# Rank-count matmuls moved from the head-transpose PSUM bank to spare columns of the logits bank, with the Scalar engine's mixing and router loop reordered

A Trainium2 kernel in raw Bass, reviewed for correctness before it was run.

## The reference

~~~python
import math
import jax, jax.numpy as jnp
from jax import lax
import numpy as np
D_MODEL = 1024
BATCH = 1
SEQ = 1024
DEPTH = 1
MEM_LEN = 256
CONV_CH = D_MODEL // 4
CONV_K = 3
DIFF_HEADS = 4
DIFF_QK_DIM = D_MODEL // 16
DIFF_V_DIM = 2 * DIFF_QK_DIM
MEM_HEADS = 4
MEM_HEAD_DIM = D_MODEL // 16
DIFF_QK_TOTAL = DIFF_HEADS * 2 * DIFF_QK_DIM
DIFF_V_TOTAL = DIFF_HEADS * DIFF_V_DIM
MEM_TOTAL = MEM_HEADS * MEM_HEAD_DIM
IN_WIDTH = 3 * CONV_CH + 2 * DIFF_QK_TOTAL + DIFF_V_TOTAL + MEM_TOTAL
MIX_WIDTH = CONV_CH + DIFF_V_TOTAL + MEM_TOTAL
IN_SPLITS = (CONV_CH, 2 * CONV_CH, 3 * CONV_CH,
             3 * CONV_CH + DIFF_QK_TOTAL,
             3 * CONV_CH + 2 * DIFF_QK_TOTAL,
             3 * CONV_CH + 2 * DIFF_QK_TOTAL + DIFF_V_TOTAL)
N_BUCKETS = 32
MAX_DISTANCE = 128
Q_BLOCK = 128
N_EXPERTS = 32
TOP_K = 4
D_EXPERT = D_MODEL
SWIGLU_ALPHA = 1.702
SWIGLU_LIMIT = 7.0
EXPERT_BLOCK = 128
EPS = 1e-5
NEG = -1e30
kernel_name = "hymba_conv_diffattn_mem_moe_block"
def rmsnorm(x, g):
    xf = x.astype(jnp.float32)
    y = xf * lax.rsqrt(jnp.mean(xf * xf, axis=-1, keepdims=True) + EPS)
    return (y * g.astype(jnp.float32)).astype(x.dtype)
def causal_short_conv(u, w):
    rhs = w[:, None, :].astype(u.dtype)
    return lax.conv_general_dilated(
        u, rhs, window_strides=(1,), padding=[(CONV_K - 1, 0)],
        dimension_numbers=("NWC", "WIO", "NWC"), feature_group_count=u.shape[-1])
def t5_bucket(n):
    max_exact = N_BUCKETS // 2
    nf = jnp.maximum(n, 1).astype(jnp.float32)
    large = max_exact + (jnp.log(nf / max_exact) / math.log(MAX_DISTANCE / max_exact)
                         * (N_BUCKETS - max_exact)).astype(jnp.int32)
    large = jnp.minimum(large, N_BUCKETS - 1)
    return jnp.where(n < max_exact, n, large)
def diff_attention(q, k, v, lam, rel_bias):
    S = q.shape[1]
    scale = DIFF_QK_DIM ** -0.5
    outs = []
    for i in range(S // Q_BLOCK):
        q0 = i * Q_BLOCK
        kv_len = q0 + Q_BLOCK
        qb = q[:, q0:kv_len]
        kb = k[:, :kv_len]
        vb = v[:, :kv_len]
        s = jnp.einsum("bqhcd,bkhcd->bhcqk", qb, kb).astype(jnp.float32) * scale
        q_pos = q0 + jnp.arange(Q_BLOCK, dtype=jnp.int32)
        k_pos = jnp.arange(kv_len, dtype=jnp.int32)
        dist = q_pos[:, None] - k_pos[None, :]
        bias = jnp.transpose(rel_bias[t5_bucket(jnp.maximum(dist, 0))], (2, 0, 1)).astype(jnp.float32)
        s = jnp.where((dist >= 0)[None, None, None], s + bias[None, :, None], NEG)
        p = jax.nn.softmax(s, axis=-1)
        p_diff = p[:, :, 0] - lam * p[:, :, 1]
        outs.append(jnp.einsum("bhqk,bkhd->bqhd", p_diff.astype(vb.dtype), vb))
    return jnp.concatenate(outs, axis=1)
def memory_attention(qm, mem_h, w_mem_kv):
    B, M, _ = mem_h.shape
    kv = mem_h @ w_mem_kv
    km, vm = jnp.split(kv, 2, axis=-1)
    km = km.reshape(B, M, MEM_HEADS, MEM_HEAD_DIM)
    vm = vm.reshape(B, M, MEM_HEADS, MEM_HEAD_DIM)
    s = jnp.einsum("bshd,bmhd->bhsm", qm, km).astype(jnp.float32) * (MEM_HEAD_DIM ** -0.5)
    p = jax.nn.softmax(s, axis=-1)
    return jnp.einsum("bhsm,bmhd->bshd", p.astype(vm.dtype), vm)
def moe_ffn(h, router_w, router_b, w_gate_up, b_gate_up, w_down, b_down):
    T, D = h.shape
    logits = (h @ router_w).astype(jnp.float32) + router_b.astype(jnp.float32)
    top_logit, top_idx = lax.top_k(logits, TOP_K)
    gates = jax.nn.softmax(top_logit, axis=-1)
    n_slots = T * TOP_K
    flat_e = top_idx.reshape(-1).astype(jnp.int32)
    flat_tok = jnp.repeat(jnp.arange(T, dtype=jnp.int32), TOP_K)
    flat_g = gates.reshape(-1)
    order = jnp.argsort(flat_e)
    sorted_e = flat_e[order]
    counts = jnp.bincount(flat_e, length=N_EXPERTS).astype(jnp.int32)
    padded = (counts + EXPERT_BLOCK - 1) // EXPERT_BLOCK * EXPERT_BLOCK
    start = jnp.cumsum(counts) - counts
    pad_end = jnp.cumsum(padded)
    pad_start = pad_end - padded
    dest = pad_start[sorted_e] + jnp.arange(n_slots, dtype=jnp.int32) - start[sorted_e]
    n_blocks = -(-n_slots // EXPERT_BLOCK) + N_EXPERTS
    n_pad = n_blocks * EXPERT_BLOCK
    tok_buf = jnp.full((n_pad,), T, jnp.int32).at[dest].set(flat_tok[order])
    gate_buf = jnp.zeros((n_pad,), jnp.float32).at[dest].set(flat_g[order])
    block_e = jnp.searchsorted(pad_end, jnp.arange(n_blocks, dtype=jnp.int32) * EXPERT_BLOCK, side="right")
    block_e = jnp.minimum(block_e, N_EXPERTS - 1).astype(jnp.int32)
    h_pad = jnp.concatenate([h, jnp.zeros((1, D), h.dtype)], axis=0)
    def expert_block(args):
        tok, g, e = args
        xb = h_pad[tok]
        gu = xb @ w_gate_up[e] + b_gate_up[e]
        gate, up = jnp.split(gu, 2, axis=-1)
        gate = jnp.minimum(gate, SWIGLU_LIMIT)
        up = jnp.clip(up, -SWIGLU_LIMIT, SWIGLU_LIMIT)
        act = (up + 1.0) * (gate * jax.nn.sigmoid(SWIGLU_ALPHA * gate))
        y = act @ w_down[e] + b_down[e]
        return y * g[:, None].astype(y.dtype)
    yb = lax.map(expert_block, (tok_buf.reshape(n_blocks, EXPERT_BLOCK),
                                gate_buf.reshape(n_blocks, EXPERT_BLOCK), block_e))
    out = jax.ops.segment_sum(yb.reshape(n_pad, D), tok_buf, num_segments=T + 1)
    return out[:T]
def setup_inputs(seed: int = 0) -> dict:
    key = jax.random.key(seed)
    ks = jax.random.split(key, 20)
    f32 = jnp.float32
    L, D = DEPTH, D_MODEL
    nrm = lambda k, shape, s: jax.random.normal(k, shape, f32) * s
    gain = lambda k, shape: 1.0 + 0.01 * jax.random.normal(k, shape, f32)
    return {
        "x": jax.random.normal(ks[0], (BATCH, SEQ, D), f32),
        "mem": jax.random.normal(ks[1], (BATCH, MEM_LEN, D), f32),
        "rel_bias": nrm(ks[2], (N_BUCKETS, DIFF_HEADS), 0.5),
        "attn_norm_g": gain(ks[3], (L, D)),
        "w_mix_in": nrm(ks[4], (L, D, IN_WIDTH), D ** -0.5),
        "conv_w": nrm(ks[5], (L, CONV_K, CONV_CH), CONV_K ** -0.5),
        "lambda_qk": nrm(ks[6], (L, 4, DIFF_QK_DIM), 0.1),
        "diff_subln_g": gain(ks[7], (L, DIFF_V_DIM)),
        "mem_norm_g": gain(ks[8], (L, D)),
        "w_mem_kv": nrm(ks[9], (L, D, 2 * MEM_TOTAL), D ** -0.5),
        "w_mix_out": nrm(ks[10], (L, MIX_WIDTH, D), MIX_WIDTH ** -0.5),
        "ffn_norm_g": gain(ks[11], (L, D)),
        "router_w": nrm(ks[12], (L, D, N_EXPERTS), D ** -0.5),
        "router_b": nrm(ks[13], (L, N_EXPERTS), 0.01),
        "w_gate_up": nrm(ks[14], (L, N_EXPERTS, D, 2 * D_EXPERT), D ** -0.5),
        "b_gate_up": nrm(ks[15], (L, N_EXPERTS, 2 * D_EXPERT), 0.01),
        "w_down": nrm(ks[16], (L, N_EXPERTS, D_EXPERT, D), D_EXPERT ** -0.5),
        "b_down": nrm(ks[17], (L, N_EXPERTS, D), 0.01),
        "final_norm_g": gain(ks[18], (D,)),
    }
def reference(x, mem, rel_bias, attn_norm_g, w_mix_in, conv_w, lambda_qk, diff_subln_g,
              mem_norm_g, w_mem_kv, w_mix_out, ffn_norm_g, router_w, router_b,
              w_gate_up, b_gate_up, w_down, b_down, final_norm_g):
    B, S, D = x.shape
    for l in range(DEPTH):
        lam_init = 0.8 - 0.6 * math.exp(-0.3 * l)
        h = rmsnorm(x, attn_norm_g[l])
        proj = h @ w_mix_in[l]
        u, g_b, g_c, q, k, v, qm = jnp.split(proj, IN_SPLITS, axis=-1)
        y_conv = g_b * causal_short_conv(g_c * u, conv_w[l])
        lq = lambda_qk[l].astype(jnp.float32)
        lam = jnp.exp(jnp.sum(lq[0] * lq[1])) - jnp.exp(jnp.sum(lq[2] * lq[3])) + lam_init
        q = q.reshape(B, S, DIFF_HEADS, 2, DIFF_QK_DIM)
        k = k.reshape(B, S, DIFF_HEADS, 2, DIFF_QK_DIM)
        v = v.reshape(B, S, DIFF_HEADS, DIFF_V_DIM)
        o = diff_attention(q, k, v, lam, rel_bias)
        o = rmsnorm(o, diff_subln_g[l]) * (1.0 - lam_init)
        y_diff = o.reshape(B, S, DIFF_V_TOTAL).astype(x.dtype)
        mem_h = rmsnorm(mem, mem_norm_g[l])
        y_mem = memory_attention(qm.reshape(B, S, MEM_HEADS, MEM_HEAD_DIM), mem_h, w_mem_kv[l])
        y_mem = y_mem.reshape(B, S, MEM_TOTAL)
        mix = jnp.concatenate([y_conv, y_diff, y_mem], axis=-1)
        x = x + mix @ w_mix_out[l]
        h = rmsnorm(x, ffn_norm_g[l]).reshape(B * S, D)
        x = x + moe_ffn(h, router_w[l], router_b[l], w_gate_up[l], b_gate_up[l],
                        w_down[l], b_down[l]).reshape(B, S, D)
    return rmsnorm(x, final_norm_g)
_drawn_inputs = setup_inputs
def setup_inputs(seed=0):
    import zlib
    import numpy as np
    out = dict(_drawn_inputs(seed))
    spreads = {}
    factors = {'diff_subln_g': 19.639,
     'mem_norm_g': 23.475,
     'b_gate_up': 34.859,
     'b_down': 118.953,
     'final_norm_g': 193.134,
     'ffn_norm_g': 5.739,
     'router_b': 19.197}
    for name, (base, spread) in spreads.items():
        noise = np.random.default_rng([zlib.crc32(name.encode()), seed]).standard_normal(out[name].shape)
        drawn = base * np.exp(spread * noise) if base else spread * noise
        out[name] = __import__('jax').numpy.asarray(drawn.astype(out[name].dtype))
    for name, factor in factors.items():
        out[name] = (out[name] * factor).astype(out[name].dtype)
    return out
~~~

## The kernel before

This version passed the check below.

Parts that the change does not touch are left out, as marked.

~~~python
import math
from contextlib import ExitStack
import numpy as np
import concourse.bass as bass
from concourse import mybir
f32 = mybir.dt.float32
bf16 = mybir.dt.bfloat16
i32 = mybir.dt.int32
u32 = mybir.dt.uint32
ALU = mybir.AluOpType
ACT = mybir.ActivationFunctionType
AX = mybir.AxisListType
P = 128
D = 1024
S = 1024
KD = D // P
NT = S // P
HALF = 512
MEM = 256
HEADS = 4
QK = 64
VD = 128
UW = 256
EXPERTS = 32
TOPK = 4
BUCKETS = 32
MAX_DISTANCE = 128
EPS = 1e-5
NEG = -1e30
LAM_INIT = 0.8 - 0.6 * math.exp(-0.3 * 0)
ALPHA = 1.702
LIMIT = 7.0
SCALE = QK ** -0.5
SLOTS = 12
PHASE1_SLOTS = 4
GU_UNITS = 8
DOWN_UNITS = 4
CAP = 384
BLOCKS = CAP // P
MAX_ITEMS = EXPERTS + S * TOPK // CAP
ENTRIES = MAX_ITEMS + 2
SIZES = [128, 160, 192, 224, 256, 320, 384]
LIST = EXPERTS * S
LIST_PAD = P
ROWS = S + P
LINE = S + P
# ... lines 47 to 54 left out
def hymba_kernel(nc, a, out):
    ctx = ExitStack()
    with ctx:
        def sb(name, shape, dt=f32):
            return ctx.enter_context(nc.sbuf_tensor(name, shape, dt))
        def sem(name):
            return ctx.enter_context(nc.semaphore(name))
        line_d = nc.dram_tensor("bias_line", (HEADS, LINE), f32, kind="Internal").ap()
        h_d = nc.dram_tensor("normed_rows", (ROWS, D), f32, kind="Internal").ap()
        acc_d = nc.dram_tensor("residual_rows", (ROWS, D), f32, kind="Internal").ap()
        list_d = nc.dram_tensor("expert_lists", (LIST + LIST_PAD, 2), f32, kind="Internal").ap()
# ... lines 66 to 169 left out
        ps = ctx.enter_context(nc.psum_tensor("ps", [P, 8, 512], f32))
# ... lines 171 to 243 left out
        NG = len(groups)
# ... lines 245 to 257 left out
        def _(sp):
# ... lines 259 to 306 left out
            for i in range(NT + 1):
                if i < NT:
                    if i >= 2:
                        sp.wait_ge(s["x2_out"], 16 * (i - 1))
                        sp.wait_ge(s["e_x2_sq"], i - 1)
                        sp.wait_ge(s["e_xn"], i - 1)
                    sp.dma_start(wk[:, i % 2, :], x_v[P * i:P * i + P, :]).then_inc(s_x[i % 2], 16)
                if i >= 1:
                    j = i - 1
                    sp.wait_ge(s["e_x2"], 2 * i)
                    sp.dma_start(acc_d[P * j:P * j + P, :], wk[:, j % 2, :]).then_inc(s["x2_out"], 16)
                    sp.wait_ge(s["e_xn"], i)
# ... lines 319 to 329 left out
            sp.wait_ge(s["e_mix"], 2 * NT)
            sp.wait_ge(s["e_oT"], NT)
            for u in range(SLOTS):
                sp.dma_start(slot(u), unit_source(0, u)).then_inc(s_w[u], 16)
            sp.wait_ge(s["tab_made"], 1)
            with sp.Fori(0, MAX_ITEMS) as k:
                here = sp.value_load(table[2:3, bass.ds(k + 2, 1)], min_val=0, max_val=CAP + 1)
                with sp.If(here > 0):
                    e = sp.value_load(table[0:1, bass.ds(k + 2, 1)], min_val=0, max_val=EXPERTS - 1)
                    for u in range(SLOTS):
                        if u < GU_UNITS:
                            sp.wait_ge(s["gate_ready"] if u % 2 == 0 else s["up_ready"], k * 8 + (2 * (u // 2) + 2))
                        else:
                            sp.wait_ge(s["down_ready"], k * 8 + (2 * (u - GU_UNITS) + 2))
# ... lines 344 to 360 left out
        def _(pool):
            pool.memset(ident[:, :], 0.0).then_inc(s["pool_chain"], 1)
            pool.wait_ge(s["pool_chain"], 1)
            pool.affine_select(out=ident[:, :], in_=ident[:, :], compare_op=ALU.not_equal, fill=1.0, base=0,
                               pattern=[[-1, P]], channel_multiplier=1).then_inc(s["ident_made"], 1)
            pool.memset(eps[:, :], EPS).then_inc(s["ident_made"], 1)
            pool.memset(blank[:, :, :], 0.0).then_inc(s["pool_chain"], 1)
            pool.memset(zeros, 0.0).then_inc(s["pool_chain"], 1)
# ... lines 369 to 376 left out
            pool.memset(rev[:, :], 0.0).then_inc(s["pool_chain"], 1)
            pool.memset(ones_b[:, :], 1.0).then_inc(s["pool_chain"], 1)
            pool.memset(line_neg[:, :], NEG).then_inc(s["pool_chain"], 1)
            pool.iota(iota_ei[:, :], pattern=[[1, EXPERTS]], base=0, channel_multiplier=0).then_inc(s["pool_chain"], 1)
            pool.iota(iota_pi[:, :], pattern=[[0, 1]], base=-1, channel_multiplier=1).then_inc(s["pool_chain"], 1)
            pool.iota(pay.bitcast(i32)[:, :, :, 0], pattern=[[P, NT], [0, TOPK]], base=0, channel_multiplier=1).then_inc(s["pool_chain"], 1)
            pool.wait_ge(s["pool_chain"], 10)
            pool.affine_select(out=rev[:, :], in_=rev[:, :], compare_op=ALU.not_equal, fill=1.0, base=1 - P,
# ... lines 385 to 391 left out
            for i in range(NT):
# ... lines 393 to 395 left out
                for c in range(TOPK):
                    pool.indirect_dma_start(
                        list_d[:, :], bass.IndirectOffsetOnAxis(ap=dest_i[:, i, c:c + 1], axis=0),
                        pay[:, i, c, :], None).then_inc(s["listed"], 16)
            pool.wait_ge(s["listed"], 16 * NT * TOPK)
            pool.wait_ge(s["xn_out0"], 16 * NT // 2)
            pool.wait_ge(s["xn_out1"], 16 * NT // 2)
# ... lines 403 to 461 left out
        def _(pe):
            def mm(o, l, r, first, last):
                return pe.matmul(o, l, r, start=first, stop=last)
            pe.wait_ge(s["ident_made"], 1)
# ... lines 466 to 477 left out
            for g in range(NG):
# ... lines 479 to 490 left out
                if g >= 8:
                    pe.wait_ge(s["proj_act"] if g % 2 == 0 else s["proj_dve"], g // 2 - 3)
                w = slot(u % PHASE1_SLOTS)
                bank = ps[:, g % 8, :]
# ... lines 495 to 510 left out
                elif kind == "km":
                    for n in range(2):
                        for k in range(KD):
                            last = mm(pair[:, n, :], w[:, k, P * n:P * n + P], memT[:, k, :], k == 0, k == KD - 1)
                else:
                    for n in range(2):
                        for k in range(KD):
                            last = mm(pair[:, n, :], memT[:, k, P * n:P * n + P], w[:, k, :], k == 0, k == KD - 1)
                last.then_inc(s["proj_done"], 1)
            pe.wait_ge(s["proj_act"], NG // 2)
            pe.wait_ge(s["proj_dve"], NG // 2)
            for i in range(NT + 2):
                if i < NT:
                    if i >= 2:
                        pe.wait_ge(s["ms_exp"], 4 * (i - 1))
                    for h in range(HEADS):
                        q = 64 * (h % 2)
                        last = mm(ps[:, 2 * (i % 2) + h % 2, MEM * (h // 2):MEM * (h // 2) + MEM],
                                  qmT[q:q + QK, h // 2, P * i:P * i + P], kmT[q:q + QK, h // 2, :], True, True)
                    last.then_inc(s["ms_done"], 1)
# ... lines 531 to 539 left out
                if i >= 2:
# ... lines 541 to 545 left out
                    for h in range(HEADS):
                        at = 2 * (h % 2) + h // 2
                        for m in range(2):
                            last = mm(ps[64 * (h % 2):64 * (h % 2) + 64, 6 + j % 2, P * (h // 2):P * (h // 2) + P],
                                      vm[:, m, QK * h:QK * h + QK],
                                      wk[:, 2 + j % 2, P * (2 * at + m):P * (2 * at + m) + P], m == 0, m == 1)
                    last.then_inc(s["ms_av"], 1)
            NU = NT * HEADS
# ... lines 554 to 557 left out
            for j in range(NU + 2):
                if j < NU:
                    i, h = divmod(j, HEADS)
                    kv = P * (i + 1)
                    for c in range(2):
                        if j >= 1:
                            pe.wait_ge(s["ds_read"], 2 * j - 1 + c)
                        for n in range(0, kv, 512):
                            last = mm(ps[:, 2 * c + n // 512, 0:min(512, kv - n)], qT[QK * c:QK * c + QK, h, P * i:P * i + P],
                                      kT[QK * c:QK * c + QK, h, n:min(n + 512, kv)], True, True)
                        last.then_inc(s["ds_done"], 1)
                if 1 <= j <= NU:
                    n = j - 1
                    pe.wait_ge(s["ds_diff"], n + 1)
                    if n >= 1:
                        pe.wait_ge(s["ds_t_act"], n)
                    for b in range(n // HEADS + 1):
                        last = pe.transpose(ps[:, 4 + b // 4, P * (b % 4):P * (b % 4) + P], wk[:, 2 * (n % 2), P * b:P * b + P], ident[:, :])
                    last.then_inc(s["ds_turned"], 1)
                if j >= 2:
                    n = j - 2
                    i, h = divmod(n, HEADS)
                    pe.wait_ge(s["ds_t_act"], n + 1)
                    if n >= 2:
                        pe.wait_ge(s["ds_out"], n - 1)
                    for b in range(i + 1):
                        last = mm(ps[:, 6 + n % 2, 0:VD], wk[:, 4 + n % 2, P * b:P * b + P], v_rows[:, b, VD * h:VD * h + VD], b == 0, b == i)
                    last.then_inc(s["ds_av"], 1)
            pe.wait_ge(s["ds_out"], NU)
            for n in range(4):
                pe.wait_ge(s_w[n], 64)
            pe.wait_ge(s["consts_made"], 1)
            def turn_heads(i):
                pe.wait_ge(s["e_y"], i + 1)
                if i >= 4:
                    pe.wait_ge(s["e_rank_read"], i - 3)
                if i >= 1:
                    pe.wait_ge(s["e_oT_act"], i)
                for h in range(HEADS):
                    last = pe.transpose(ps[:, 4, P * h:P * h + P], o_all[:, i, P * h:P * h + P], ident[:, :])
                last.then_inc(s["e_oT"], 1)
            turn_heads(0)
            for i in range(NT + 2):
                if i < NT:
                    pe.wait_ge(s["e_oT_act"], i + 1)
                    if i >= 2:
                        pe.wait_ge(s["e_x2"], 2 * (i - 1))
                    for half in range(2):
                        for q in range(2):
                            w = slot(2 * half + q)
                            for k in range(KD):
                                l = (conv_b[:, k, P * i:P * i + P] if k < 2 else mixT[:, k, P * i:P * i + P])
                                last = mm(ps[:, 2 * (i % 2) + half, UW * q:UW * q + UW], l, w[:, k, :], k == 0, k == KD - 1)
                        last.then_inc(s["e_mix"], 1)
                if 1 <= i <= NT:
                    j = i - 1
                    pe.wait_ge(s["e_xn"], j + 1)
                    if j >= 1:
                        pe.wait_ge(s["e_hT_act"], j)
                        pe.wait_ge(s["e_hT_dve"], j)
                    for k in range(KD):
                        last = pe.transpose(ps[:, 5 + k // 4, P * (k % 4):P * (k % 4) + P], wk[:, 2 + j % 2, P * k:P * k + P], ident[:, :])
                    last.then_inc(s["e_hT"], 1)
                if i + 1 < NT:
                    turn_heads(i + 1)
                if 1 <= i <= NT:
                    j = i - 1
                    pe.wait_ge(s["e_hT_act"], j + 1)
                    pe.wait_ge(s["e_hT_dve"], j + 1)
                    if j >= 1:
                        pe.wait_ge(s["e_log_read"], j)
                    for k in range(KD):
                        last = mm(ps[:, 7, 0:EXPERTS], h2T[:, k, :], router_w[:, k, :], k == 0, k == KD - 1)
                    last.then_inc(s["e_log"], 1)
                if i >= 2:
                    j = i - 2
                    pe.wait_ge(s["e_chosen"], j + 1)
                    if j >= 1:
                        pe.wait_ge(s["e_rank_read"], j)
                    pe.wait_ge(s["e_oT_act"], min(i + 2, NT))
                    for b in range(j + 1):
                        last = mm(ps[:, 4, 0:EXPERTS], (tri if b == j else ones_b)[:, :], chosen_b[:, b, :], b == 0, b == j)
                    last.then_inc(s["e_rank"], 1)
            pe.wait_ge(s["e_rank_read"], NT)
            for b in range(NT):
                last = mm(ps[:, 4, 0:EXPERTS], ones_b[:, :], chosen_b[:, b, :], b == 0, b == NT - 1)
            last.then_inc(s["e_rank"], 1)
            pe.wait_ge(s["tab_f"], 1)
            pe.transpose(ps[0:4, 5, 0:64], table_f[:, :], ident[0:64, 0:64]).then_inc(s["tab_ps"], 1)
            pe.wait_ge(s["tab_made"], 1)
            def turn_x(b, done):
                pe.wait_ge(s_gather[b], done * 16 + 16)
                if b > 0:
                    pe.wait_ge(s_xact[b - 1], done + 1)
                    pe.wait_ge(s_xdve[b - 1], done + 1)
                for half in range(2):
                    for k in range(4):
                        last = pe.transpose(ps[:, 4 + half, P * k:P * k + P],
                                            xg[:, b, HALF * half + P * k:HALF * half + P * k + P], ident[:, :])
                    last.then_inc(s_xps[b], 1)
            def turn_y(b, it):
                if b > 0:
                    pe.wait_ge(s_yact[b - 1], it + 1)
                    pe.wait_ge(s_ydve[b - 1], it + 1)
                for half in range(2):
                    for m in range(4):
                        last = pe.transpose(ps[:, 6 + half, P * m:P * m + P], yT[:, 4 * half + m, P * b:P * b + P], ident[:, :])
                    last.then_inc(s_yps[b], 1)
            def turn_rows(it, size_last, size_next):
                for b in range(BLOCKS):
                    if size_next is not None:
                        with pe.If(size_next > P * b + 1):
                            turn_x(b, it + 1)
                        with pe.Else():
                            pe.sem_inc(s_xps[b], 2)
                    with pe.If(size_last > P * b + 1):
# ... lines 674 to 676 left out
            def up_products(it, n):
# ... lines 678 to 681 left out
                for j in range(KD):
                    if j in (2, 4):
                        sizes.append(pe.value_load(table[2:3, bass.ds(it + j - 2, 1)], min_val=0, max_val=CAP + 1))
                    for bank, side, read, ready in ((j % 2, 0, "gate_read", "gate_ready"), (2 + j % 2, 1, "up_read", "up_ready")):
                        u = 2 * (j // 2) + side
                        if j % 2 == 0:
                            pe.wait_ge(s_w[u], it * 16 + (80 if u < PHASE1_SLOTS else 16))
                        if j < 2:
                            pe.wait_ge(s["yT_act"] if j == 0 else s["yT_dve"], it * 4 + 1 + side)
                        else:
                            pe.wait_ge(s[read], it * 8 + 1 + (j - 1))
                        for k in range(KD):
                            last = mm(ps[:, bank, 0:n], slot(u)[:, k, P * (j % 2):P * (j % 2) + P], xT[:, k, 0:n], k == 0, k == KD - 1)
                        last.then_inc(s[ready], 1)
                return sizes
            def down_products(it, n):
                for m in range(KD):
# ... lines 699 to 701 left out
                    if m >= 4:
                        pe.wait_ge(s["yT_act"] if m % 2 == 0 else s["yT_dve"], it * 4 + 2 + (m - 4) // 2 + 1)
                    if m == 1:
                        pe.wait_ge(s["up_read"], it * 8 + 9)
                    for k in range(KD):
                        if m == 0 and k in (0, 6, 7):
                            pe.wait_ge(s["act_ready"], it * 8 + 1 + (6 if k == 0 else k + 1))
                        last = mm(ps[:, m % 4, 0:n], slot(u)[:, k, P * (m % 2):P * (m % 2) + P], actT[:, k, 0:n], k == 0, k == KD - 1)
                    last.then_inc(s["down_ready"], 1)
            for b in range(BLOCKS):
# ... lines 712 to 727 left out
        def _(act):
            act.wait_ge(s["ident_made"], 2)
            for t in range(10):
                act.wait_ge(s_x[t % 4], 16 * (t // 4 + 1))
                act.activation(wk[:, 4, :], wk[:, t % 4, :], ACT.Square, accum_out=ssq[:, t:t + 1]).then_inc(s["act_chain"], 1)
                act.wait_ge(s["act_chain"], t + 1)
                act.activation(std[:, t:t + 1], ssq[:, t:t + 1], ACT.Sqrt, scale=1.0 / D, bias=eps[:, :]).then_inc(s["x_std"], 1)
                if t in (3, 7, 9):
                    act.wait_ge(s["x_turned"], t + 1)
                    if t == 3:
                        act.wait_ge(s["vecT_made"], 1)
                    for k in range(0, KD, 2):
                        gain = (mem_g if t == 9 else attn_g)[:, k:k + 1]
                        to = memT[:, k, :] if t == 9 else hT[:, k, HALF * (t // 4):HALF * (t // 4) + HALF]
                        act.activation(to, ps[:, k, 0:to.shape[1]], ACT.Identity, scale=gain).then_inc(s["h_act"], 1)
            for g in range(0, NG, 2):
                act.wait_ge(s["proj_done"], g + 1)
                if groups[g][1] == "line":
                    act.wait_ge(s["lists_blank"], 64)
                act.activation(group_dest(g), group_source(g), ACT.Copy).then_inc(s["proj_act"], 1)
            act.wait_ge(s["dve_chain"], 14)
            act.activation(lam[:, 2:4], lam[:, 0:2], ACT.Exp).then_inc(s["lam_exp"], 1)
            for i in range(NT + 1):
                if i < NT:
# ... lines 752 to 755 left out
                    for h in range(HEADS):
                        act.activation(wk[:, i % 2, MEM * h:MEM * h + MEM],
                                       ps[:, 2 * (i % 2) + h // 2, MEM * (h % 2):MEM * (h % 2) + MEM], ACT.Exp,
                                       scale=SCALE, bias=m_neg[:, i % 2, h:h + 1], accum_out=m_sum[:, i % 2, h:h + 1])\
                            .then_inc(s["ms_exp"], 1)
                if i >= 1:
                    j = i - 1
                    act.wait_ge(s["ms_turned"], j + 1)
                    if j >= 2:
                        act.wait_ge(s["ms_av"], j - 1)
                    act.activation(wk[:, 2 + j % 2, 0:512], ps[:, 4, :], ACT.Copy).then_inc(s["ms_t_act"], 1)
            NU = NT * HEADS
            act.wait_ge(s["ms_turned"], NT)
            act.wait_ge(s["ms_av"], NT)
            for j in range(NU + 2):
                if j < NU:
                    kv = P * (j // HEADS + 1)
                    for c in range(2):
                        act.wait_ge(s["ds_read"], 2 * j + c + 1)
                        src = wk[:, 2 * (j % 2) + c, 0:kv]
                        act.activation(src, src, ACT.Exp, bias=d_neg[:, j % 2, c:c + 1], accum_out=d_sum[:, j % 2, c:c + 1])\
                            .then_inc(s["ds_exp"], 1)
                if 1 <= j <= NU:
                    n = j - 1
                    nb = n // HEADS + 1
                    act.wait_ge(s["ds_turned"], n + 1)
                    if n >= 2:
                        act.wait_ge(s["ds_av"], n - 1)
                    act.activation(wk[:, 4 + n % 2, 0:P * nb], ps[:, 4:6, :].rearrange("p b n -> p (b n)")[:, 0:P * nb], ACT.Copy)\
                        .then_inc(s["ds_t_act"], 1)
                if j >= 2:
                    n = j - 2
                    i, h = divmod(n, HEADS)
                    act.wait_ge(s["ds_av"], n + 1)
                    act.activation(o_all[:, i, VD * h:VD * h + VD], ps[:, 6 + n % 2, 0:VD], ACT.Copy,
                                   scale=d_inv[:, n % 3, 0:1]).then_inc(s["ds_out"], 1)
                    act.wait_ge(s["ds_out"], n + 1)
                    act.activation(sq_junk[:, :], o_all[:, i, VD * h:VD * h + VD], ACT.Square,
                                   accum_out=o_ssq[:, n:n + 1]).then_inc(s["ds_sq"], 1)
            act.wait_ge(s["ds_sq"], NU)
            act.activation(o_std[:, :], o_ssq[:, :], ACT.Sqrt, scale=1.0 / VD, bias=eps[:, :]).then_inc(s["ds_sq"], 1)
            for i in range(NT + 1):
                if i < NT:
                    act.wait_ge(s["e_oT"], i + 1)
                    act.activation(mixT[:, 2:6, P * i:P * i + P], ps[:, 4, :].rearrange("p (h t) -> p h t", h=HEADS), ACT.Copy)\
                        .then_inc(s["e_oT_act"], 1)
                if i >= 1:
                    j = i - 1
                    act.wait_ge(s["e_x2"], 2 * j + 2)
                    act.activation(wk[:, 4, :], wk[:, j % 2, :], ACT.Square, accum_out=e_ssq[:, j:j + 1]).then_inc(s["act_chain"], 1)
                    act.wait_ge(s["act_chain"], 10 + j + 1)
                    act.activation(e_std[:, j:j + 1], e_ssq[:, j:j + 1], ACT.Sqrt, scale=1.0 / D, bias=eps[:, :]).then_inc(s["e_x2_sq"], 1)
                    act.wait_ge(s["e_hT"], j + 1)
                    if j >= 1:
                        act.wait_ge(s["e_log"], j)
                    act.activation(h2T[:, 0:4, :], ps[:, 5, :].rearrange("p (k t) -> p k t", t=P), ACT.Copy).then_inc(s["e_hT_act"], 1)
                    act.wait_ge(s["e_chosen"], j + 1)
                    act.activation(top_exp[:, :], top8[:, 0:TOPK], ACT.Exp, bias=top_neg[:, :], accum_out=top_sum[:, :]).then_inc(s["e_exp"], 1)
            act.preload_act_table(ACT.Sigmoid)
            act.wait_ge(s["tab_made"], 1)
            def read_x(b, done):
                act.wait_ge(s_xps[b], done * 2 + 1)
                act.activation(xT[:, 0:4, P * b:P * b + P], ps[:, 4, :].rearrange("p (k t) -> p k t", t=P), ACT.Copy)\
                    .then_inc(s_xact[b], 1)
            def read_y(b, it):
                act.wait_ge(s_yps[b], it * 2 + 1)
                act.wait_ge(s["idx_moved"], it + 1)
                act.wait_ge(s_scatter[b], it * 16)
                act.activation(y_rows[:, b, 0:512], ps[:, 6, :], ACT.Copy, scale=idx_last[:, b, 1:2]).then_inc(s_yact[b], 1)
            def read_rows(it, size_last, size_next):
                for b in range(BLOCKS):
                    if size_next is not None:
                        with act.If(size_next > P * b + 1):
                            read_x(b, it + 1)
                        with act.Else():
                            act.sem_inc(s_xact[b], 1)
                    with act.If(size_last > P * b + 1):
                        read_y(b, it)
                    with act.Else():
                        act.sem_inc(s_yact[b], 1)
            def gate_sigmoids(it, n):
                for j in range(KD):
                    act.wait_ge(s["gate_read"], it * 8 + 1 + (j + 1))
                    act.wait_ge(s["act_ready"], it * 8 + 1 + max(j - 1, 0))
                    act.activation(sig_b[:, j % 2, 0:n], gate_b[:, j % 2, 0:n], ACT.Sigmoid, scale=ALPHA).then_inc(s["sig_ready"], 1)
            def down_part(it, n):
                act.wait_ge(s["bias_now"], it * 2 + 2)
                for m in range(0, KD, 2):
                    act.wait_ge(s["down_ready"], it * 8 + (m + 1))
                    act.activation(yT[:, m, 0:n], ps[:, m % 4, 0:n], ACT.Identity, bias=b_now[:, 16 + m:17 + m]).then_inc(s["yT_act"], 1)
            for b in range(BLOCKS):
                read_x(b, 0)
            act.sem_inc(s["sig_ready"], 1)
            act.sem_inc(s["yT_act"], 2)
            with act.Fori(0, MAX_ITEMS + 1) as it:
                kind_now = act.value_load(table[3:4, bass.ds(it + 1, 1)], min_val=0, max_val=len(SIZES) + 1)
                with act.If(kind_now > 0):
                    size_last = act.value_load(table[2:3, bass.ds(it, 1)], min_val=0, max_val=CAP + 1)
                    size_next = act.value_load(table[2:3, bass.ds(it + 2, 1)], min_val=0, max_val=CAP + 1)
                    def item(n):
                        if n > 0:
                            gate_sigmoids(it, n)
                            read_rows(it, size_last, size_next)
                            down_part(it, n)
                        else:
                            read_rows(it, size_last, None)
                    for_size(act, kind_now, item)
            for t in range(NT):
                act.wait_ge(s_final[t % 4], 16 * (t // 4 + 1))
                act.activation(wk[:, 4, :], wk[:, t % 4, :], ACT.Square, accum_out=e_ssq[:, t:t + 1]).then_inc(s["act_chain"], 1)
                act.wait_ge(s["act_chain"], 18 + t + 1)
                act.activation(e_std[:, t:t + 1], e_ssq[:, t:t + 1], ACT.Sqrt, scale=1.0 / D, bias=eps[:, :]).then_inc(s_fsq, 1)
        @block.vector
        def _(dve):
# ... lines 870 to 877 left out
            for t in range(10):
# ... lines 879 to 881 left out
                if t in (3, 7, 9):
                    dve.wait_ge(s["x_turned"], t + 1)
                    for k in range(1, KD, 2):
                        gain = (mem_g if t == 9 else attn_g)[:, k:k + 1]
                        to = memT[:, k, :] if t == 9 else hT[:, k, HALF * (t // 4):HALF * (t // 4) + HALF]
                        dve.tensor_scalar(to, ps[:, k, 0:to.shape[1]], gain, None, ALU.mult).then_inc(s["h_dve"], 1)
            dve.wait_ge(s["small_in"], 80)
# ... lines 889 to 914 left out
            for i in range(NT + 2):
# ... lines 916 to 932 left out
                if i >= 2:
                    j = i - 2
                    dve.wait_ge(s["ms_av"], j + 1)
                    dve.tensor_copy(mixT[:, 6:8, P * j:P * j + P], ps[:, 6 + j % 2, 0:256].rearrange("p (c t) -> p c t", c=2)).then_inc(s["ms_out"], 1)
            dve.wait_ge(s["lam_exp"], 1)
            link(dve.tensor_tensor(lam[:, 4:5], lam[:, 3:4], lam[:, 2:3], ALU.subtract))
            link(dve.tensor_scalar(lam[:, 5:6], lam[:, 4:5], -LAM_INIT, None, ALU.add))
            NU = NT * HEADS
# ... lines 941 to 947 left out
                sc = wk[:, 2 * (j % 2) + c, 0:kv]
                raw = ps[:, 2 * c:2 * c + 2, :].rearrange("p b n -> p (b n)")[:, 0:kv]
                link(dve.scalar_tensor_tensor(out=sc, in0=raw, scalar=SCALE, in1=master[:, h, S - kv:S], op0=ALU.mult, op1=ALU.add))
                dve.tensor_reduce(d_neg[:, j % 2, c:c + 1], sc, axis=AX.X, op=ALU.max, negate=True).then_inc(s["ds_read"], 1)
            def difference(n):
                kv = P * (n // HEADS + 1)
                dve.wait_ge(s["ds_exp"], 2 * n + 2)
                if n >= 3:
                    dve.wait_ge(s["ds_out"], n - 2)
                link(dve.reciprocal(d_inv[:, n % 3, :], d_sum[:, n % 2, :]))
                link(dve.scalar_tensor_tensor(out=d_lam[:, n % 2:n % 2 + 1], in0=d_sum[:, n % 2, 0:1], scalar=lam[:, 5:6],
                                              in1=d_inv[:, n % 3, 1:2], op0=ALU.mult, op1=ALU.mult))
                p0, p1 = wk[:, 2 * (n % 2), 0:kv], wk[:, 2 * (n % 2) + 1, 0:kv]
                dve.scalar_tensor_tensor(out=p0, in0=p1, scalar=d_lam[:, n % 2:n % 2 + 1], in1=p0, op0=ALU.mult, op1=ALU.add)\
                    .then_inc(s["ds_diff"], 1)
            for j in range(NU + 1):
                if j < NU:
                    scores_read(j, 0)
                if j >= 1:
                    difference(j - 1)
                if j < NU:
                    scores_read(j, 1)
            dve.wait_ge(s["ds_sq"], NU + 1)
            link(dve.reciprocal(o_rs[:, :], o_std[:, :]))
            def norm_heads(i):
                ov = o_all[:, i, :].rearrange("p (h n) -> p h n", h=HEADS)
                link(dve.tensor_tensor(ov, ov, o_rs[:, HEADS * i:HEADS * i + HEADS].unsqueeze(2).broadcast_to((P, HEADS, VD)), ALU.mult))
                dve.tensor_tensor(ov, ov, sub_g[:, :].unsqueeze(1).broadcast_to((P, HEADS, VD)), ALU.mult).then_inc(s["e_y"], 1)
            def ranks_read(j):
                dve.wait_ge(s["e_rank"], j + 1)
                dve.tensor_copy(place[:, :], ps[:, 4, 0:EXPERTS]).then_inc(s["e_rank_read"], 1)
                dve.wait_ge(s["e_rank_read"], j + 1)
            norm_heads(0)
            norm_heads(1)
            dve.wait_ge(s["consts_made"], 1)
            for i in range(NT + 2):
                if i < NT:
                    if i + 2 < NT:
                        norm_heads(i + 2)
                    dve.wait_ge(s_x[i % 2], 16 * (3 + i // 2 + 1))
                    for half in range(2):
                        dve.wait_ge(s["e_mix"], 2 * i + half + 1)
                        x_half = wk[:, i % 2, HALF * half:HALF * half + HALF]
                        dve.tensor_tensor(x_half, ps[:, 2 * (i % 2) + half, :], x_half, ALU.add).then_inc(s["e_x2"], 1)
                    dve.wait_ge(s["e_x2_sq"], i + 1)
                    link(dve.reciprocal(e_rstd[:, i:i + 1], e_std[:, i:i + 1]))
                    if i >= 2:
                        dve.wait_ge(s[f"xn_out{i % 2}"], 16 * (i // 2))
                        dve.wait_ge(s["e_hT"], i - 1)
                    dve.wait_ge(s["e_x2"], 2 * i + 2)
                    if i == 0:
                        dve.wait_ge(s["gain_in"], 16)
                    dve.scalar_tensor_tensor(out=wk[:, 2 + i % 2, :], in0=wk[:, i % 2, :], scalar=e_rstd[:, i:i + 1], in1=ffn_g,
                                             op0=ALU.mult, op1=ALU.mult).then_inc(s["e_xn"], 1)
                    j = i
                    dve.wait_ge(s["e_hT"], j + 1)
                    if j >= 1:
                        dve.wait_ge(s["e_log"], j)
                    dve.tensor_copy(h2T[:, 4:8, :], ps[:, 6, :].rearrange("p (k t) -> p k t", t=P)).then_inc(s["e_hT_dve"], 1)
                    dve.wait_ge(s["e_log"], j + 1)
                    dve.tensor_tensor(logits[:, :], ps[:, 7, 0:EXPERTS], router_b[:, :], ALU.add).then_inc(s["e_log_read"], 1)
                    dve.wait_ge(s["e_log_read"], j + 1)
                    link(dve.max(top8[:, :], logits[:, :]))
                    link(dve.tensor_scalar(top_neg[:, :], top8[:, 0:1], -1.0, None, ALU.mult))
                    link(dve.max_index(top8i[:, :], top8[:, :], logits[:, :]))
                    link(dve.tensor_copy(top_e[:, j, :], top8i[:, 0:TOPK]))
                    link(dve.tensor_scalar(chosen[:, :], iota_e[:, :], top_e[:, j, 0:1], None, ALU.is_equal))
                    for c in range(1, TOPK):
                        to = chosen_b[:, j, :] if c == TOPK - 1 else chosen[:, :]
                        ins = dve.scalar_tensor_tensor(out=to, in0=iota_e[:, :], scalar=top_e[:, j, c:c + 1], in1=chosen[:, :],
                                                       op0=ALU.is_equal, op1=ALU.add)
                        if c < TOPK - 1:
                            link(ins)
                        else:
                            ins.then_inc(s["e_chosen"], 1)
                    dve.wait_ge(s["e_exp"], j + 1)
                    link(dve.reciprocal(top_inv[:, :], top_sum[:, :]))
                    link(dve.tensor_scalar(pay[:, j, :, 1], top_exp[:, :], top_inv[:, :], None, ALU.mult))
                if 1 <= i <= NT:
                    j = i - 1
                    ranks_read(j)
                    link(dve.scalar_tensor_tensor(out=place[:, :], in0=iota_e[:, :], scalar=float(S), in1=place[:, :], op0=ALU.mult, op1=ALU.add))
                    for c in range(TOPK):
                        ins = dve.scalar_tensor_tensor(out=dest_j[:, c, :], in0=iota_e[:, :], scalar=top_e[:, j, c:c + 1], in1=place[:, :],
                                                       op0=ALU.is_equal, op1=ALU.mult)
                    link(ins)
# ... lines 1034 to 1036 left out
            cnt, nch, end, start, tmp, oh = (t32[:, n, :] for n in range(6))
            e0 = place[0:64, :]
            jj = iota_p[0:64, :]
            link(dve.tensor_copy(cnt, e0))
# ... lines 1041 to 1052 left out
            link(dve.scalar_tensor_tensor(out=t1[:, 4:5], in0=t1[:, 3:4], scalar=-float(CAP), in1=t1[:, 2:3], op0=ALU.mult, op1=ALU.add))
            link(dve.tensor_scalar(t1[:, 4:5], t1[:, 4:5], float(CAP), None, ALU.min))
            link(dve.tensor_scalar(t1[:, 5:6], t1[:, 0:1], float(EXPERTS), None, ALU.is_lt))
            link(dve.scalar_tensor_tensor(out=t1[:, 5:6], in0=jj, scalar=0.0, in1=t1[:, 5:6], op0=ALU.is_ge, op1=ALU.mult))
# ... lines 1057 to 1089 left out
            def activations(it, n):
                dve.wait_ge(s["bias_now"], it * 2 + 2)
                for j in range(KD + 1):
                    if j < KD:
# ... lines 1094 to 1096 left out
                        dve.wait_ge(s["act_ready"], it * 8 + 1 + max(j - 1, 0))
                        dve.tensor_scalar(g, ps[:, j % 2, 0:n], b_now[:, j:j + 1], LIMIT, ALU.add, ALU.min).then_inc(s["gate_read"], 1)
                        dve.wait_ge(s["up_ready"], it * 8 + (j + 1))
                        dve.tensor_scalar(u, ps[:, 2 + j % 2, 0:n], b_now[:, 8 + j:9 + j], LIMIT + 1.0, ALU.add, ALU.min).then_inc(s["up_read"], 1)
                    if j >= 1:
                        m = j - 1
# ... lines 1103 to 1142 left out
_INS = ["x", "mem", "rel_bias", "attn_norm_g", "w_mix_in", "conv_w", "lambda_qk", "diff_subln_g", "mem_norm_g",
        "w_mem_kv", "w_mix_out", "ffn_norm_g", "router_w", "router_b", "w_gate_up", "b_gate_up", "w_down", "b_down",
        "final_norm_g"]
def kernel(**inputs):
# ... lines 1147 to 1153 left out
    for key, value in arrays.items():
        aps[key[3:]] = nc.dram_tensor(key, value.shape, mybir.dt.from_np(value.dtype), kind="ExternalInput").ap()
    out = nc.dram_tensor("out_rows", (1, S, D), f32, kind="ExternalOutput").ap()
# ... lines 1157 to 1160 left out
~~~

## The change

In the mixing, norm and router phase, the expert-rank counts shared PSUM bank 4 with the transposes of the attention heads, so the Tensor engine had to wait for one before starting the other. The change gives the ranks their own columns, `ps[:, 7, P:P + EXPERTS]`, next to the logits at columns 0 to 31, and drops the two waits that the sharing needed. The Scalar engine now copies the next tile's turned heads right after its half of `h2T`, before it waits for the router's choice. The Tensor engine can then start the next mix product sooner.

~~~diff
--- before.py
+++ after.py
@@ -588,10 +588,8 @@
                 pe.wait_ge(s_w[n], 64)
             pe.wait_ge(s["consts_made"], 1)
             def turn_heads(i):
                 pe.wait_ge(s["e_y"], i + 1)
-                if i >= 4:
-                    pe.wait_ge(s["e_rank_read"], i - 3)
                 if i >= 1:
                     pe.wait_ge(s["e_oT_act"], i)
                 for h in range(HEADS):
                     last = pe.transpose(ps[:, 4, P * h:P * h + P], o_all[:, i, P * h:P * h + P], ident[:, :])
@@ -633,15 +631,14 @@
                     j = i - 2
                     pe.wait_ge(s["e_chosen"], j + 1)
                     if j >= 1:
                         pe.wait_ge(s["e_rank_read"], j)
-                    pe.wait_ge(s["e_oT_act"], min(i + 2, NT))
                     for b in range(j + 1):
-                        last = mm(ps[:, 4, 0:EXPERTS], (tri if b == j else ones_b)[:, :], chosen_b[:, b, :], b == 0, b == j)
+                        last = mm(ps[:, 7, P:P + EXPERTS], (tri if b == j else ones_b)[:, :], chosen_b[:, b, :], b == 0, b == j)
                     last.then_inc(s["e_rank"], 1)
             pe.wait_ge(s["e_rank_read"], NT)
             for b in range(NT):
-                last = mm(ps[:, 4, 0:EXPERTS], ones_b[:, :], chosen_b[:, b, :], b == 0, b == NT - 1)
+                last = mm(ps[:, 7, P:P + EXPERTS], ones_b[:, :], chosen_b[:, b, :], b == 0, b == NT - 1)
             last.then_inc(s["e_rank"], 1)
             pe.wait_ge(s["tab_f"], 1)
             pe.transpose(ps[0:4, 5, 0:64], table_f[:, :], ident[0:64, 0:64]).then_inc(s["tab_ps"], 1)
             pe.wait_ge(s["tab_made"], 1)
@@ -793,25 +790,28 @@
                     act.activation(sq_junk[:, :], o_all[:, i, VD * h:VD * h + VD], ACT.Square,
                                    accum_out=o_ssq[:, n:n + 1]).then_inc(s["ds_sq"], 1)
             act.wait_ge(s["ds_sq"], NU)
             act.activation(o_std[:, :], o_ssq[:, :], ACT.Sqrt, scale=1.0 / VD, bias=eps[:, :]).then_inc(s["ds_sq"], 1)
-            for i in range(NT + 1):
-                if i < NT:
-                    act.wait_ge(s["e_oT"], i + 1)
-                    act.activation(mixT[:, 2:6, P * i:P * i + P], ps[:, 4, :].rearrange("p (h t) -> p h t", h=HEADS), ACT.Copy)\
-                        .then_inc(s["e_oT_act"], 1)
-                if i >= 1:
-                    j = i - 1
-                    act.wait_ge(s["e_x2"], 2 * j + 2)
-                    act.activation(wk[:, 4, :], wk[:, j % 2, :], ACT.Square, accum_out=e_ssq[:, j:j + 1]).then_inc(s["act_chain"], 1)
-                    act.wait_ge(s["act_chain"], 10 + j + 1)
-                    act.activation(e_std[:, j:j + 1], e_ssq[:, j:j + 1], ACT.Sqrt, scale=1.0 / D, bias=eps[:, :]).then_inc(s["e_x2_sq"], 1)
-                    act.wait_ge(s["e_hT"], j + 1)
-                    if j >= 1:
-                        act.wait_ge(s["e_log"], j)
-                    act.activation(h2T[:, 0:4, :], ps[:, 5, :].rearrange("p (k t) -> p k t", t=P), ACT.Copy).then_inc(s["e_hT_act"], 1)
-                    act.wait_ge(s["e_chosen"], j + 1)
-                    act.activation(top_exp[:, :], top8[:, 0:TOPK], ACT.Exp, bias=top_neg[:, :], accum_out=top_sum[:, :]).then_inc(s["e_exp"], 1)
+            def heads_turned(i):
+                act.wait_ge(s["e_oT"], i + 1)
+                act.activation(mixT[:, 2:6, P * i:P * i + P], ps[:, 4, :].rearrange("p (h t) -> p h t", h=HEADS), ACT.Copy)\
+                    .then_inc(s["e_oT_act"], 1)
+            heads_turned(0)
+            heads_turned(1)
+            for i in range(1, NT + 1):
+                j = i - 1
+                act.wait_ge(s["e_x2"], 2 * j + 2)
+                act.activation(wk[:, 4, :], wk[:, j % 2, :], ACT.Square, accum_out=e_ssq[:, j:j + 1]).then_inc(s["act_chain"], 1)
+                act.wait_ge(s["act_chain"], 10 + j + 1)
+                act.activation(e_std[:, j:j + 1], e_ssq[:, j:j + 1], ACT.Sqrt, scale=1.0 / D, bias=eps[:, :]).then_inc(s["e_x2_sq"], 1)
+                act.wait_ge(s["e_hT"], j + 1)
+                if j >= 1:
+                    act.wait_ge(s["e_log"], j)
+                act.activation(h2T[:, 0:4, :], ps[:, 5, :].rearrange("p (k t) -> p k t", t=P), ACT.Copy).then_inc(s["e_hT_act"], 1)
+                if i + 1 < NT:
+                    heads_turned(i + 1)
+                act.wait_ge(s["e_chosen"], j + 1)
+                act.activation(top_exp[:, :], top8[:, 0:TOPK], ACT.Exp, bias=top_neg[:, :], accum_out=top_sum[:, :]).then_inc(s["e_exp"], 1)
             act.preload_act_table(ACT.Sigmoid)
             act.wait_ge(s["tab_made"], 1)
             def read_x(b, done):
                 act.wait_ge(s_xps[b], done * 2 + 1)
@@ -974,9 +974,9 @@
                 link(dve.tensor_tensor(ov, ov, o_rs[:, HEADS * i:HEADS * i + HEADS].unsqueeze(2).broadcast_to((P, HEADS, VD)), ALU.mult))
                 dve.tensor_tensor(ov, ov, sub_g[:, :].unsqueeze(1).broadcast_to((P, HEADS, VD)), ALU.mult).then_inc(s["e_y"], 1)
             def ranks_read(j):
                 dve.wait_ge(s["e_rank"], j + 1)
-                dve.tensor_copy(place[:, :], ps[:, 4, 0:EXPERTS]).then_inc(s["e_rank_read"], 1)
+                dve.tensor_copy(place[:, :], ps[:, 7, P:P + EXPERTS]).then_inc(s["e_rank_read"], 1)
                 dve.wait_ge(s["e_rank_read"], j + 1)
             norm_heads(0)
             norm_heads(1)
             dve.wait_ge(s["consts_made"], 1)
~~~

## The check

The check is the build for the chip, then a run in the instruction-level simulator with its race detector on. The run must end, and the outputs must be finite and agree with the reference within bounds. The ways it can end:

A. it passes
B. a data race: two accesses to the same memory (SBUF, PSUM or DRAM) that nothing orders, a PSUM bank conflict among them
C. a semaphore race: a wait that different increments can meet, or an increment or clear that is not ordered with a wait and can change what the wait sees
D. deadlock or hang: instructions wait on each other for ever, whether the build finds the cycle, the simulator stops, or the run times out
E. NaN or inf turns up in an output or on the way
F. wrong values: finite, but they differ from the reference by more than the check allows
G. a read of memory that was never written or still holds another tile's data, or an access out of bounds
H. the build refuses the kernel: no space, an operand or instruction that the hardware rules do not allow, or a check of the builder such as low-precision accumulation
I. the chip stops the program with an error

## The review, before the run

**Bank 4, now only head transposes.** PE writes it in `turn_heads(i)` and ACT reads it in `heads_turned(i)`. `pe.wait_ge(s["e_oT_act"], i)` orders write i after read i-1, and `act.wait_ge(s["e_oT"], i + 1)` orders the read. No rank access to bank 4 is left, so the two deleted waits are not needed there. Safe.

**ACT reorder, deadlock.**
- `heads_turned(0)` and `heads_turned(1)` need `turn_heads(0)` and `turn_heads(1)`. DVE's two `norm_heads` calls before its loop feed these.
- In trip i, `heads_turned(i+1)` needs PE's `turn_heads(i+1)`. PE issues that in its trip i, after the transposes that raise `e_hT` to i and before the logits matmul.
- ACT has already passed `e_hT >= i` by then, and `e_y >= i+2` comes from DVE trip i-1.
- PE's wait for `e_hT_act >= i` is met before ACT reaches `heads_turned(i+1)`.
- Trips 0, 1 and 2 were walked through and no cycle appears. ACT makes 8 `e_oT_act` increments (tiles 0, 1, then 2 to 7 in trips 1 to 6), and PE's largest wait is 8.

**Other ACT buffers.** `top8` and `top_exp` stay ordered by `e_chosen` and `e_exp`. `h2T` is ordered by `e_log`, `wk[:, 4, :]` is used only by ACT here, and `mixT` is ordered by `e_oT_act`. Safe.

**Written-bits in bank 7.** Each rank group and each logits group runs from start to stop on PE without interleaving. The other group's start flag clears bits but leaves data. Columns 0–31 and 128–159 do not overlap, so values stay right as far as PE accumulation goes.

**Bank 7, logits write against rank read.** PE's logits(i-1) waits for `e_hT_dve >= i`. DVE raises that in its trip i-1, after `ranks_read(i-3)` in trip i-2. The previous rank result has been read before the logits matmul writes. Safe.

**Bank 7, rank write against logits read: least trust.** PE trip i issues logits(i-1), then rank(i-2). Take i = 2:
- logits(1) completes and raises `e_log` to 2. That releases DVE's `dve.tensor_tensor(logits[:, :], ps[:, 7, 0:EXPERTS], router_b[:, :], ALU.add)`.
- PE's next instruction is the rank(0) matmul into `ps[:, 7, P:P + EXPERTS]`. Its only wait is `pe.wait_ge(s["e_chosen"], 1)`, met when tile 0 was routed, before logits(1) began.
- In general rank(j) waits for `e_chosen >= j+1` and `e_rank_read >= j`. Both come from DVE work before its read of logits(j+1).
- The matching `e_log_read` wait guards only the next logits matmul, one PE trip later.
- In the other direction, DVE waits for `e_rank` only in `ranks_read(j)`, after the logits read.

So for j = 0 to 6, a PE write and a DVE read of bank 7 on all 128 partitions have no order between them. They are released almost together, so they should overlap in time as well.

Disjoint columns do not help. The Trainium skill's PSUM page says that a Tensor-engine write and a Vector-engine access to one bank and quadrant at once is a collision, whatever the addresses. Before the change this read was of bank 7 while the ranks went to bank 4. The other visible code keeps its engines apart by bank: banks 5 and 6 for the two halves of `h2T`, and even and odd banks in the down products.

The missing wait is `pe.wait_ge(s["e_log_read"], j + 2)` before the rank matmuls for j up to 6. rank(7) is safe, since `e_chosen >= 8` follows the read of logits(7). The final total is safe behind `e_rank_read >= NT`.

**Later users of banks 5 and 7.** The table transpose into bank 5 and the later row transposes into bank 7 follow `tab_f` and `tab_made`, which depend on the last rank read. Safe.

**Shapes and dtypes.** `[128, 32]` f32 at column 128 fits the 512-column bank, and the read slice matches the write slice. The build should accept it.

The remaining doubt is whether the race detector judges PSUM by bank or by bytes. By bytes, this version would pass.

Chances: A 16%, B 77%, C 1%, D 1%, E 0.5%, F 2%, G 1%, H 0.5%, I 1%.

Forecast: B.

## The result

The version failed with a data race.

~~~text
PsumBankConflict: PSUM bank conflict (core 0): DVE READ(ps) and the earlier PE WRITE(ps) both use PSUM bank 7, partitions 0-31, and nothing orders them: the earlier instruction is PE instruction #1202 and engine DVE is only synchronized with PE instructions through #1201. Two engines may not access one 2048-byte PSUM bank within the same 32-partition quadrant at the same time, reads included and whether or not their bytes overlap (here partitions 0-127 on PE and 0-127 on DVE): the bank is one single-ported RAM per partition and the hardware does not arbitrate. On trn2 the NEFF runs to completion and NRT reports TRAINIUM_NC_ERROR_TYPE_PSUM_COLLISION (NRT_EXEC_COMPLETED_WITH_ERR, code 1004), a colliding read can return corrupted data and a colliding Activation or DVE write is mostly dropped; measured for every pairing of a PE write, an Activation read or write and a DVE read or write in one block, clean across quadrants and across banks. Order the two with a semaphore wait, or put them on different banks. (neuron-cc's scheduler fences such pairs, in a pass concourse does not run; Tile serializes the accesses to each PSUM bank.)
Prior Instruction I-2297 :  PE Matmult wait:S[e_chosen]>=1 out=[dt.float32@ps_set+3712:[[4096, 128], [1, 32]]] in=[dt.bfloat16@chosen_b_set:[[256, 128], [1, 32]], dt.bfloat16@tri_set:[[128, 128], [1, 128]]] start_tensor_calc=True stop_tensor_calc=True tile_size=(128, 128) tile_position=(0, 0)  update:S[e_rank]++1
Current Instruction I-8368 : DVE TensorTensor wait:S[e_log]>=2 out=[dt.float32@logits_set:[[32, 128], [1, 32]]] in=[dt.float32@ps_set+3584:[[4096, 128], [1, 32]], dt.float32@router_b_set:[[32, 128], [1, 32]]] op=AluOpType.add  update:S[e_log_read]++1
~~~

## The repair

A later version passed the same check. Against the failing version:

~~~diff
--- before.py
+++ after.py
@@ -583,18 +583,20 @@
                     for b in range(i + 1):
                         last = mm(ps[:, 6 + n % 2, 0:VD], wk[:, 4 + n % 2, P * b:P * b + P], v_rows[:, b, VD * h:VD * h + VD], b == 0, b == i)
                     last.then_inc(s["ds_av"], 1)
             pe.wait_ge(s["ds_out"], NU)
             for n in range(4):
                 pe.wait_ge(s_w[n], 64)
             pe.wait_ge(s["consts_made"], 1)
             def turn_heads(i):
                 pe.wait_ge(s["e_y"], i + 1)
+                if i >= 4:
+                    pe.wait_ge(s["e_rank_read"], i - 3)
                 if i >= 1:
                     pe.wait_ge(s["e_oT_act"], i)
                 for h in range(HEADS):
                     last = pe.transpose(ps[:, 4, P * h:P * h + P], o_all[:, i, P * h:P * h + P], ident[:, :])
                 last.then_inc(s["e_oT"], 1)
             turn_heads(0)
             for i in range(NT + 2):
                 if i < NT:
                     pe.wait_ge(s["e_oT_act"], i + 1)
@@ -626,24 +628,25 @@
                         pe.wait_ge(s["e_log_read"], j)
                     for k in range(KD):
                         last = mm(ps[:, 7, 0:EXPERTS], h2T[:, k, :], router_w[:, k, :], k == 0, k == KD - 1)
                     last.then_inc(s["e_log"], 1)
                 if i >= 2:
                     j = i - 2
                     pe.wait_ge(s["e_chosen"], j + 1)
                     if j >= 1:
                         pe.wait_ge(s["e_rank_read"], j)
+                    pe.wait_ge(s["e_oT_act"], min(i + 2, NT))
                     for b in range(j + 1):
-                        last = mm(ps[:, 7, P:P + EXPERTS], (tri if b == j else ones_b)[:, :], chosen_b[:, b, :], b == 0, b == j)
+                        last = mm(ps[:, 4, 0:EXPERTS], (tri if b == j else ones_b)[:, :], chosen_b[:, b, :], b == 0, b == j)
                     last.then_inc(s["e_rank"], 1)
             pe.wait_ge(s["e_rank_read"], NT)
             for b in range(NT):
-                last = mm(ps[:, 7, P:P + EXPERTS], ones_b[:, :], chosen_b[:, b, :], b == 0, b == NT - 1)
+                last = mm(ps[:, 4, 0:EXPERTS], ones_b[:, :], chosen_b[:, b, :], b == 0, b == NT - 1)
             last.then_inc(s["e_rank"], 1)
             pe.wait_ge(s["tab_f"], 1)
             pe.transpose(ps[0:4, 5, 0:64], table_f[:, :], ident[0:64, 0:64]).then_inc(s["tab_ps"], 1)
             pe.wait_ge(s["tab_made"], 1)
             def turn_x(b, done):
                 pe.wait_ge(s_gather[b], done * 16 + 16)
                 if b > 0:
                     pe.wait_ge(s_xact[b - 1], done + 1)
                     pe.wait_ge(s_xdve[b - 1], done + 1)
@@ -969,19 +972,19 @@
                     scores_read(j, 1)
             dve.wait_ge(s["ds_sq"], NU + 1)
             link(dve.reciprocal(o_rs[:, :], o_std[:, :]))
             def norm_heads(i):
                 ov = o_all[:, i, :].rearrange("p (h n) -> p h n", h=HEADS)
                 link(dve.tensor_tensor(ov, ov, o_rs[:, HEADS * i:HEADS * i + HEADS].unsqueeze(2).broadcast_to((P, HEADS, VD)), ALU.mult))
                 dve.tensor_tensor(ov, ov, sub_g[:, :].unsqueeze(1).broadcast_to((P, HEADS, VD)), ALU.mult).then_inc(s["e_y"], 1)
             def ranks_read(j):
                 dve.wait_ge(s["e_rank"], j + 1)
-                dve.tensor_copy(place[:, :], ps[:, 7, P:P + EXPERTS]).then_inc(s["e_rank_read"], 1)
+                dve.tensor_copy(place[:, :], ps[:, 4, 0:EXPERTS]).then_inc(s["e_rank_read"], 1)
                 dve.wait_ge(s["e_rank_read"], j + 1)
             norm_heads(0)
             norm_heads(1)
             dve.wait_ge(s["consts_made"], 1)
             for i in range(NT + 2):
                 if i < NT:
                     if i + 2 < NT:
                         norm_heads(i + 2)
                     dve.wait_ge(s_x[i % 2], 16 * (3 + i // 2 + 1))
~~~

## Which parts matter

Each of these was run through the same check:

- only the part of the repair at lines 592 to 592 (from `if i >= 1:`) of the failing version: failed with a data race, as before
- only the part of the repair at lines 640 to 640 (from `last = mm(ps[:, 7, P:P + EXPERTS], ones_b[:, :], chosen_b[:, b, :], b `) of the failing version: failed with a data race, as before
- only the part of the repair at lines 978 to 978 (from `dve.tensor_copy(place[:, :], ps[:, 7, P:P + EXPERTS]).then_inc(s["e_ra`) of the failing version: failed with a data race, as before
- the repair without its part at lines 592 to 592 (from `if i >= 1:`) of the failing version: passed the check
- the repair without its part at lines 635 to 636 (from `for b in range(j + 1):`) of the failing version: failed with a data race, as before
- the repair without its part at lines 640 to 640 (from `last = mm(ps[:, 7, P:P + EXPERTS], ones_b[:, :], chosen_b[:, b, :], b `) of the failing version: gave wrong values ("output 0 (1, 1024, 1024): relative error 1.216e-01 (under 2e-2 is asked for); farthest at (0, 971, 857): 2.9809048175811768 for -749.6221923828125")

## Why

**The two instructions.** The tool names a PE matmul and a DVE read in PSUM bank 7.
- The matmul writes at element offset 3712, which is 7·512 + 128, so it is `ps[:, 7, P:P + EXPERTS]`. It waits for `e_chosen` >= 1 and uses `tri`, with start and stop both true. That is the rank product for j = 0.
- The read starts at 3584 = 7·512 and waits for `e_log` >= 2. That is `dve.tensor_tensor(logits[:, :], ps[:, 7, 0:EXPERTS], router_b[:, :], ALU.add)` for tile 1.

**Why nothing orders them.** In PE trip i = 2 the code issues logits(1), whose last matmul raises `e_log` to 2. Rank(0) follows directly.
- DVE's wait covers PE only up to that last logits matmul. This fits "only synchronized with PE instructions through #1201" against #1202 for the rank matmul.
- In the other direction, rank(0) waits only for `e_chosen` >= 1, which DVE raised for tile 0 before it read logits(1).
- PE's `e_log_read` wait guards the next logits product, not the rank.

PE trip 1 has no rank product, since that block needs i >= 2. Trip 2 is therefore the first place where this pair can meet. The columns are disjoint, but the check works by bank and quadrant. In the earlier version the ranks were in bank 4, so the pair did not exist.

**What the repair does.** It moves the ranks back to bank 4: the per-tile matmul, the final total and DVE's copy in `ranks_read`. Bank 7 then holds only logits in this phase. This ends the sharing of bank 7 between ranks and logits and does not merely silence the check.
- Without the per-tile part (lines 635 to 636) the run still ends in a data race, because the ranks still land in bank 7. The text of that race is not printed.
- Without line 640 the total goes to bank 7 while DVE reads bank 4. By the code, DVE then picks up rank(7)'s result as the expert counts, and the run gave wrong values with relative error 1.216e-01. It reported no race, which fits the total being ordered behind `e_rank_read` >= NT.
- Line 640 alone and line 978 alone each still failed with a data race as before, because the per-tile ranks stayed in bank 7. These two lines keep writer and reader on one address and do not remove the race by themselves.

**The restored waits.** The wait for `e_rank_read` in `turn_heads` is not needed: the repair without it passed. The code shows why. For i >= 4, `e_y` >= i + 1 comes from `norm_heads(i)` in DVE trip i - 2. That follows `ranks_read(i - 4)` in trip i - 3, which raised `e_rank_read` to i - 3.

`pe.wait_ge(s["e_oT_act"], min(i + 2, NT))` was not tested apart from the per-tile matmul. By reading, it is needed once ranks use bank 4. PE issues `turn_heads(i + 1)` in the same trip, and no other visible wait makes PE hold rank(i - 2) until ACT has copied those heads out.

**Unrelated.** The reordered ACT loop stays in the repaired version, which passes.

**Not settled.** Keeping the ranks in bank 7 and adding `pe.wait_ge(s["e_log_read"], min(j + 2, NT))` before the per-tile matmuls should also order the pair; not run. Whether it would be faster than sharing bank 4 is not shown.

## On a chip

Yes, if the two accesses overlap in time. The tool message and the Trainium skill's PSUM page both say that a Tensor-engine write and a Vector-engine read of one bank and quadrant raise `PSUM_COLLISION` (status 1004) even at different columns, and that the read, here the router logits, can return wrong data. No chip run is shown, so how often the two would overlap is open.

## The review in hindsight

The review was right, and it named the very pair that the tool reported. The deciding step was to follow PE's program order after logits(1) and to ask what the next instruction waits for: "Its only wait is `pe.wait_ge(s["e_chosen"], 1)`, met when tile 0 was routed, before logits(1) began." The review also placed the existing `e_log_read` wait one PE trip too late to help.

Two of its clearances are supported by the later runs. The final total left in bank 7 gave wrong values but no race, and the reordered ACT loop passes unchanged.

One statement went further than its evidence: "so they should overlap in time as well". No line of code gives the timing, and the check needs only the missing order. The review was right that bank 4 no longer needed the two waits. By the code, the `e_rank_read` wait was already implied by `e_y`, and the repair without that wait passed.

## What to carry to other kernels

When a result moves into spare columns of another PSUM bank, list every access of every engine to that bank and find the semaphore that orders each cross-engine pair in both directions. Disjoint columns do not count, because the conflict is per bank and 32-partition quadrant. A semaphore raised by one matmul covers nothing that the Tensor engine issues after it, so look at the next matmul into the same bank while the reader is still released. Waits that guarded the old bank need not order the new pairs, so check each of them again.
